# A change to a kernel

A Trainium2 kernel in raw Bass. Each change is traced through the code before it is run; then its result is given, and at the end why.

## The inputs

From the reference program:

~~~python
D_MODEL = 1024
BATCH = 1
SEQ = 512
DEPTH = 1
HEAD_DIM = 128
MIX_WIDTH = D_MODEL
GDN_WIDTH = MIX_WIDTH // 2
RET_WIDTH = MIX_WIDTH - GDN_WIDTH
GDN_HEADS = GDN_WIDTH // HEAD_DIM
RET_HEADS = RET_WIDTH // HEAD_DIM
SHORT_CONV = 4
FFN_CONV = 3
D_FF = ((8 * D_MODEL // 3 + 255) // 256) * 256
CHUNK = 64
RET_ROPE_BASE = 10000.0
EPS = 1e-6
IN_SPLITS = (GDN_WIDTH, GDN_WIDTH, GDN_WIDTH, GDN_WIDTH, GDN_HEADS, GDN_HEADS,
             RET_WIDTH, RET_WIDTH, RET_WIDTH, RET_WIDTH)
IN_COLS = 4 * GDN_WIDTH + 2 * GDN_HEADS + 4 * RET_WIDTH
DEPTH_2 = 2
HEAD_DIM_2 = 64
Q_HEADS = 8
KV_HEADS = 2
GROUP = Q_HEADS // KV_HEADS
ATTN_WIDTH = Q_HEADS * HEAD_DIM_2
KV_WIDTH = KV_HEADS * HEAD_DIM_2
WINDOW = 128
BLOCK = 128
POOL_WIDTH = D_MODEL - ATTN_WIDTH
POOL_WINDOWS = (2, 4, 8, 16)
POOL_GROUPS = len(POOL_WINDOWS)
POOL_GC = POOL_WIDTH // POOL_GROUPS
EVEN_IN = ATTN_WIDTH + 2 * KV_WIDTH + ATTN_WIDTH + POOL_WIDTH + POOL_WIDTH
CONV_WIDTH = D_MODEL
CONV_K = 31
def setup_inputs(seed=0):
    out = dict(first_inputs(seed))
    for name, value in second_inputs(seed + 1).items():
        if name != "x":
            out[name + "_2"] = value
    return out
def setup_inputs(seed=0):
    import zlib
    import numpy as np
    out = dict(_drawn_inputs(seed))
    spreads = {}
    factors = {'gdn_norm_w': 4.504, 'mlp_norm_w': 2.939, 'a_sinks_2': 3.802, 'c_ln_b_2': 4.766}
    for name, (base, spread) in spreads.items():
        noise = np.random.default_rng([zlib.crc32(name.encode()), seed]).standard_normal(out[name].shape)
        drawn = base * np.exp(spread * noise) if base else spread * noise
        out[name] = __import__('jax').numpy.asarray(drawn.astype(out[name].dtype))
    for name, factor in factors.items():
        out[name] = (out[name] * factor).astype(out[name].dtype)
    return out
~~~

## The kernel

This version passes the check below. Parts that the changes do not touch are left out, as marked.

~~~python
import math
from contextlib import ExitStack
import numpy as np
import concourse.bass as bass
from concourse import mybir
P = 128
S = 512
D = 1024
KT = D // P
NB = S // P
H = 4
GW = H * P
# ... lines 13 to 31 left out
MUL, ADD, SUB = ALU.mult, ALU.add, ALU.subtract
# ... lines 33 to 66 left out
SILU_AT = {3: [0], 4: [1], 5: [2], 6: [3], 7: [4], 8: [5], 9: [6], 10: [7], 11: [8, 9], 12: [10, 11]}
T_AT = min(LEVEL_AT)
QUADS = (U1, U2, U6, U7)
WIDE = (12, U8, U8 + 4)
def unit_half(n):
    for q in QUADS:
        if 0 <= n - 2 * q < 8:
            return q + (n - 2 * q) % 4, (n - 2 * q) // 4
    return n // 2, n % 2
def halves_when_done(u):
    for q in QUADS:
        if 0 <= u - q < 4:
            return 2 * q + 5 + u - q
    for q in WIDE:
        if 0 <= u - q < 4:
            return 2 * q + 8
    return 2 * u + 2
def wide(u):
    return any(0 <= u - q < 4 for q in WIDE)
def split_when_free(p):
    if p == U5 // 2:
        return 2 * U5 - 7
    return 4 * p - 2 if 2 * (p - 2) in QUADS else 4 * (p - 1)
def m7(n):
    return M7 + n + (1 if n > SHIFT_AFTER else 0)
def squares_before(st):
    return 8 * (st if st < 3 else st - 1)
def group(p):
    return p if 2 * p < U5 else p - U5 // 2 + U4 // 2 + DOWN_GROUPS
def slot(p):
    return group(p) % 2
def loads_of_group(r):
    n = 0
    for q in range(r % 2, r + 1, 2):
        n += 0 if q < 2 else 1 if q == 2 else 3 if group(U6 // 2) <= q < group(U7 // 2) else 2
    return n
def loads_before(p):
    return loads_of_group(group(p))
def down_half(n):
    if not 2 * U4 <= n < 2 * U5:
        return None
    j, r = divmod(n - 2 * U4, DOWN_HALVES)
    if j == 0:
        return 0, FIRST_PAIR[r][0], r
    return j, min(r // 4, 2), r % 4 if r < 8 else r - 8
def build(nc, a, const, out):
    ctx = ExitStack()
    with ctx:
        base = (nc.sbuf_base + 31) // 32 * 32
        def at(name, shape, dt, off):
            return nc.alloc_sbuf_tensor_at(name, shape, dt, offset=base + off)
        def sem(name):
            return ctx.enter_context(nc.semaphore(name))
        RAW = at("raw", [P, 2, KT, 256], F32, 0)
        WH = at("w_hi", [P, 4, 4, P], F32R, 16384)
        WL = at("w_lo", [P, 4, 4, P], F32R, 24576)
        XA = at("x_a", [P, KT, 2, S], F32R, 32768)
        AR = 65536
        G = 204800
        IDENT = at("ident", [P, P], F32, G)
        ONESR = at("ones", [P, P], F32R, G + 512)
        ONES = ONESR[:, :].bitcast(F32)
        RSTD = at("rstd", [P, S], F32, G + 1024)
        ACC = at("acc", [P, S], F32, G + 3072)
        PAR = at("params", [P, NPAR], F32, G + 5120)
        VEC = PAR[:, 0:NVEC]
        GCW = PAR[:, 88:136].rearrange("p (i t) -> p i t", i=4)
        MCW = PAR[:, 136:268].rearrange("p (i t) -> p i t", i=3)
        DCW = PAR[:, 272:520].rearrange("p (i t) -> p i t", i=CK)
        RCOL = at("rstd_col", [P, NB], F32, G + 7200)
        CB = at("const_bias", [P, 4], F32, G + 7232)
        KQ = at("kq", [P, H, 2, S], F32, AR)
        V = at("v", [P, H, S], F32, AR + 16384)
        RV = at("ret_v", [P, H, NB, P], F32, AR + 24576)
        XT = at("x_t", [P, KT, S], F32, AR + 16384)
        GT = at("gates", [P, 8, S], F32, AR + 32768)
        M = at("m", [P, NB * H, P], F32, AR + 32768)
        T = at("t", [P, NB * H, P], F32, AR + 40960)
        GUH = at("decay_steps_hi", [P, NB * H, P], F32R, AR + 40960)
        GUL = at("decay_steps_lo", [P, NB * H, P], F32R, AR + 32768)
        TT = at("tt", [P, NB * H, P], F32, AR + 49152)
        QKT = at("qkt", [P, NB * H, P], F32, AR + 57344)
        GRAM = at("k_gram", [P, NB * H, P], F32, AR + 57344)
        DIAG = at("k_gram_diagonal", [P, NB * H, P], F32, AR + 65536)
        QSQ = at("q_sq_and_o_sq", [P, H, S], F32, AR + 112640)
        EB = at("eb", [P, NB * H, P], F32, AR + 65536)
        XZ = at("xz", [P, NB, H, P], F32, AR + 73728)
        LB = at("lb", [P, NB * H, P], F32, AR + 73728)
        RR = at("rr", [P, H, S], F32, AR + 73728)
        VB = at("vb", [P, H, P], F32, AR + 81920)
        KD = at("kd", [P, H, P], F32, AR + 86016)
        UU = at("uu", [P, H, P], F32, AR + 90112)
        QD = at("qd", [P, H, P], F32, AR + 92160)
        ST8 = at("state", [P, H, P], F32, AR + 94208)
        CS = at("cos_sin", [P, 2, S], F32, AR + 96256)
        DR = at("ret_decay", [P, H, S], F32, AR + 100352)
        RQ = at("rq", [P, 2, S], F32, AR + 108544)
        RK = at("rk", [P, 2, S], F32, AR + 112640)
        RS = at("ret_s", [P, NB, P], F32, AR + 116736)
        RKT = at("ret_k_by_token", [P, 3, P], F32, AR + 118784)
        RST = at("ret_state", [P, 3, P], F32, AR + 120320)
        RQX = at("ret_q_decayed", [P, 2, 3, P], F32, AR + 121856)
        SC = at("scratch", [P, 4, S], F32, AR + 124960)
        MASK = at("masks", [P, 3 * P + 6 * 64], F32, AR + 133152)
        AB = at("ab", [16, S], F32, AR + 136224)
        ABR = at("ab_raw", [P, KT, 8], F32, AR + 138272)
        SM = at("small", [P, 12, 16], F32, G + 7264)
        ABW = at("ab_hi_lo", [P, KT, 16], F32R, AR + 116736)
        ABT = SM[:, 0:2, :].rearrange("p a b -> p (a b)").rearrange("p (c e) -> p c e", e=8)
        UPPER = MASK[:, 0:P]
        LOWER = MASK[:, P:2 * P]
        BLOCK = MASK[:, 2 * P:3 * P]
        EYEB = MASK[:, 3 * P:3 * P + BK]
        BLOCK32 = MASK[:, 3 * P + BK:3 * P + BK + 32]
        DQ = at("blocks_cut", [P, NB * H, 32], F32, AR + 73728)
        DH = at("blocks_half", [P, NB * H, 16], F32, AR + 73728 + 2048)
        DB = at("blocks", [P, NB * H, BK], F32, AR + 73728 + 3072)
        XD = at("blocks_inv", [P, NB * H, BK], F32, AR + 73728 + 4096)
        XS = at("row_spread", [P, NB * H, BK], F32, AR + 73728 + 5120)
        XP = at("row_product", [P, NB * H, BK], F32, AR + 73728 + 6144)
        GG = SM[:, 2, :]
        SMR = at("small_r", [P, 12, 16], F32R, G + 7264)
        GGH = SMR[:, 5, :]
        GGL = SMR[:, 4, :]
        BETA = SM[:, 3, :]
        RKN = SM[:, 0, :]
        VBETA = SM[:, 1, :]
        KBETA = SM[:, 9, :]
        KSSQ = SM[:, 10, :]
        GC = SM[:, 4, :]
        EGC = SM[:, 5, :]
        BEN = SM[:, 6, :]
        KDC = SM[:, 7, :]
        SPR = SM[:, 8, :]
        SPM = SM[:, 9, :]
        SPB = SM[:, 10, :]
        ALD = SM[:, 11, 0:8]
        RES = at("res", [P, KT, S], F32, AR)
        XB = at("x_b", [P, KT, 2, S], F32R, AR + 16384)
        ACTS = at("mlp_act", [P, FT, 2, S], F32R, AR + 49152)
        XT2 = at("x_t2", [P, KT, S], F32, AR + 96256)
        SQ2 = at("sq2", [P, 2, S], F32, AR + 69632)
        XS2 = at("x_sums2", [P, 4, 2, 256], F32R, 32768 + 24576)
        XS3 = at("x_sums3", [P, 4, 2, 256], F32R, AR + 28672)
        XS4 = at("x_sums4", [P, 4, 2, 256], F32R, AR + 36864)
        XSUM = (ACTS[:, 0:4, :, 256:512], XS2[:, :, :, :], XS3[:, :, :, :], XS4[:, :, :, :])
        WSUM = at("w_sums", [P, 2, 4, P], F32, AR + 45056)
        XF = at("x_sums_f", [P, 5, 4, 256], F32, 32768)
        YSUM = at("y_sums", [P, 2, 256], F32, AR + 26624)
        CF = at("conv_f", [P, 4, S], F32, 32768 + 8256)
        PRODF = at("prod_f", [P, 2, S], F32, 32768 + 16448)
        SQ4B = at("sq4b", [P, 2, S], F32, AR + 16384)
        SQW = at("sq_weighted", [P, 2, S], F32, AR + 20480)
        ACCW = at("acc_weighted", [P, S], F32, AR + 24576)
        RFIN = at("rstd_final", [P, S], F32, AR + 26624)
        A3 = AR + 49152
        QS = at("q_s", [P, 4, S], F32, A3)
        KS = at("k_s", [P, S], F32, A3 + 8192)
        VS = at("v_s", [P, NB, P], F32, A3 + 10240)
        GA = at("ga", [P, 4, S], F32, A3 + 12288)
        GB = at("gb", [P, 4, S], F32, A3 + 20480)
        PL = at("pooled", [P, 4, S], F32, A3 + 28672)
        ALI = at("alibi", [P, QH, 256], F32, A3 + 36864)
        SB = at("scores", [P, 2, 4, 256], F32, A3 + 45056)
        PTS = at("probs_t", [P, 4, 2, P], F32, A3 + 53248)
        MIXF = at("mix_f", [P, 8, S], F32, A3 + 57344)
        PW = at("pool_w", [P, 4, P], F32, A3 + 73728)
        UPD = at("u_pad", [P, 3, S + 16], F32, A3 + 75776)
        ITAB = at("inv_cnt", [P, 4, 16], F32, A3 + 82112)
        AS = at("att_small", [P, 8, 8], F32, A3 + 82368)
# ... lines 237 to 256 left out
        PS = ctx.enter_context(nc.psum_tensor("ps", [P, 8, S], F32))
        MX = PS[:, 4:8, :]
# ... lines 259 to 292 left out
        g_copied, kssq_ready, rk_ready = sem("k_gram_copied"), sem("k_ssq_ready"), sem("k_1_over_norm")
        gu_ready, osq_added = sem("gu_ready"), sem("o_and_q_squares_added")
        gc_filled, gc_ready, lb_ready = sem("gc_filled"), sem("gc_ready"), sem("lb_ready")
        gcb_filled, eb_ready, x1_ready = sem("gcb_filled"), sem("eb_ready"), sem("x1_ready")
# ... lines 297 to 521 left out
        def _(gp):
            def split_lo(n, later=0):
                gp.wait_ge(w_hi, later + n + 1)
                nc.gpsimd.tensor_tensor(ring_half(WL, n), raw_half(n), f32(ring_half(WH, n)), SUB) \
# ... lines 526 to 530 left out
            nc.gpsimd.memset(CB[:, 0:1], EPS).then_inc(ones_ready, 1)
            nc.gpsimd.memset(CB[:, 1:2], EPS * EPS * P).then_inc(ones_ready, 1)
            nc.gpsimd.memset(CB[:, 2:3], 1.0).then_inc(ones_ready, 1)
            for k in range(KT):
# ... lines 535 to 538 left out
                ins = nc.gpsimd.tensor_tensor(first_ring(WL, k), first_raw(k), f32(first_ring(WH, k)), SUB)
# ... lines 540 to 570 left out
            def tap_parts_made():
# ... lines 572 to 582 left out
                nc.gpsimd.tensor_tensor(DCWL[:, 1:32, :], DCW[:, :, :], f32(DCWH[:, 1:32, :]), SUB) \
# ... lines 584 to 620 left out
        def _(act):
# ... lines 622 to 626 left out
            def step(ins):
                steps[0] += 1
                ins.then_inc(achain, 1)
                act.wait_ge(achain, steps[0])
# ... lines 631 to 660 left out
            def operand_hi(src, dst, scale):
                nc.scalar.activation(dst, src, ACT.Copy, scale=scale).then_inc(op_hi, 1)
# ... lines 663 to 669 left out
            def rstd(st, out=RSTD[:, :], summed=PS[:, 7, :]):
                act.wait_ge(stat_filled, st + 1)
                step(nc.scalar.activation(RSTD[:, :], summed, ACT.Ln, bias=CB[:, 0:1], scale=1.0 / D))
                nc.scalar.activation(out, RSTD[:, :], ACT.Exp, scale=-0.5).then_inc(rstd_ready, 1)
# ... lines 674 to 704 left out
                d = KQ[:, u % 4, u // 4, :] if u < 8 else V[:, u - 8, :]
                nc.scalar.activation(d, d, ACT.Silu).then_inc(silu_done, 1)
            def values(c):
                act.wait_ge(tok_filled, 2 * c + 2)
                for h in range(H):
                    nc.scalar.activation(VB[:, h, :], PS[:, 5, h * P:(h + 1) * P], ACT.Copy,
                                         scale=VBETA[:, 4 * c + h:4 * c + h + 1]).then_inc(tokv_ready, 1)
            def new_values(c):
                act.wait_ge(u_filled, c + 1)
                nc.scalar.activation(UU[:, :, :], PS[:, 7, :].rearrange("p (h v) -> p h v", h=H), ACT.Copy) \
                    .then_inc(u_ready, 1)
            def outputs(c):
                act.wait_ge(so_filled, 2 * c + 1)
                nc.scalar.activation(KQ[:, :, 1, c * P:(c + 1) * P],
                                     PS[:, 6, :].rearrange("p (h i) -> p h i", h=H), ACT.Copy) \
                    .then_inc(o_ready, 1)
            def output_squares(c, n):
                act.wait_ge(op_src, 4)
                act.wait_ge(o_ready, c + n)
                nc.scalar.activation(RR[:, :, c * P:(c + n) * P], KQ[:, :, 1, c * P:(c + n) * P], ACT.Square) \
                    .then_inc(rsq_ready, 1)
            def ret_out(h):
                act.wait_ge(dr_in, 16)
                act.wait_ge(rk_filled, RK_FILLED0 + 2 * h + 1)
                nc.scalar.activation(RKT[:, :, :].rearrange("p j d -> p (j d)"), PS[:, 4, 0:3 * P], ACT.Copy,
                                     scale=DR[:, h, 2 * P:2 * P + 1]).then_inc(rk_copied, 1)
                act.wait_ge(rk_filled, RK_FILLED0 + 2 * h + 2)
                nc.scalar.activation(RST[:, 0, :], PS[:, 7, 0:P], ACT.Copy).then_inc(rk_copied, 1)
                act.wait_ge(ro_filled, h + 1)
                nc.scalar.activation(RV[:, h, :, :].rearrange("p b i -> p (b i)"), PS[:, 6, :], ACT.Copy) \
                    .then_inc(ro_ready, 1)
            def ret_values():
                act.wait_ge(rcol_ready, 1)
                act.wait_ge(bank_free, 12)
                for b in range(NB):
                    if b < NB - 1:
                        act.wait_ge(rv_done, b + 1)
                    else:
                        act.wait_ge(half_done, halves_when_done(15))
                    nc.scalar.activation(RV[:, :, b, :], PS[:, b, :].rearrange("p (h d) -> p h d", h=H),
                                         ACT.Copy, scale=RCOL[:, b:b + 1]).then_inc(bank_free, 1)
            def copy_blocks():
                act.wait_ge(c2_in, 64)
                act.wait_ge(m_ready, 1)
                for r in range(0, P, 32):
                    nc.scalar.activation(DQ[r:r + 32, :, :], M[r:r + 32, :, r:r + 32], ACT.Copy) \
                        .then_inc(blocks_cut, 1)
                nc.scalar.activation(XD[:, :, :], EYEB.unsqueeze(1).broadcast_to([P, 16, BK]), ACT.Copy) \
                    .then_inc(blocks_cut, 1)
            def ret_norm(r):
                table(LN_EXP_SET)
                act.wait_ge(rssq_filled, r + 1)
                rr = RR[:, 2 * r:2 * r + 2, :]
                step(nc.scalar.activation(rr, MX[:, 0:2, :], ACT.Ln, bias=CB[:, 0:1], scale=1.0 / P))
                nc.scalar.activation(rr, rr, ACT.Exp, scale=-0.5).then_inc(rr_ready, 1)
            def ret_operand(h):
                act.wait_ge(op_src, h + 1)
                operand_hi(RV[:, h, :, :].rearrange("p b i -> p (b i)"), XA[:, h, 0, :], 1.0)
            for u in range(U1, U2):
                if u != 14:
                    if u == 15:
                        ret_values()
                    else:
                        split_first(u)
                    if u == 16:
                        copy_blocks()
                    if u == 26:
                        new_values(0)
                    split_second(u)
                for i in SILU_AT.get(u, ()):
                    tile_silu(i)
                if u == 12:
                    act.wait_ge(silu_done, 8)
                    table(LN_EXP_SET)
                    act.wait_ge(sp_in, 1)
                    step(nc.scalar.activation(SPM, SPM, ACT.Exp))
                    step(nc.scalar.activation(SPM, SPM, ACT.Ln, bias=CB[:, 2:3]))
                    step(nc.scalar.activation(ALD[:, 0:4], ALD[:, 0:4], ACT.Exp))
                    nc.scalar.activation(SPB, SPB, ACT.Exp, scale=-1.0).then_inc(sp_done, 1)
                    act.wait_ge(g_filled, 1)
# ... lines 785 to 798 stand in the diff
                    act.wait_ge(dmm_ready, 1)
                    nc.scalar.activation(T[:, :, :], T[:, :, :], ACT.Exp).then_inc(dexp, 1)
                    act.wait_ge(dmm_ready, 2)
                    nc.scalar.activation(M[:, :, :], M[:, :, :], ACT.Exp, scale=-1.0).then_inc(dexp, 1)
                if u in RET_GAP:
                    ret_out(RET_GAP.index(u))
                if u == 24:
                    values(0)
                if u == 25:
                    act.wait_ge(ro_ready, 4)
                    nc.scalar.activation(RR[:, :, :], RV[:, :, :, :].rearrange("p h b i -> p h (b i)"),
                                         ACT.Square).then_inc(rsq_ready, 1)
                    ret_norm(0)
                    act.wait_ge(ro_filled, 4)
                    act.wait_ge(qk_filled, 1)
                    nc.scalar.activation(QSQ[:, :, :], KQ[:, :, 1, :], ACT.Square, scale=P * EPS ** 0.5) \
                        .then_inc(rsq_ready, 1)
                if u == 26:
                    values(1)
                    outputs(0)
                if u == 27:
                    ret_norm(1)
                if u == 28:
                    new_values(1)
                    values(2)
                    outputs(1)
                if u == 29:
                    act.wait_ge(bank_free, M1 + 28)
                    nc.scalar.activation(GT[:, 0:4, :], GT[:, 0:4, :], ACT.Silu).then_inc(gate_done, 1)
                if u == 30:
                    new_values(2)
                    values(3)
                    outputs(2)
                if u == 31:
                    output_squares(0, 3)
                    act.wait_ge(half_done, 2 * U2 - 1)
                    ret_operand(0)
                    ret_operand(1)
                    new_values(3)
                    ret_operand(2)
                    ret_operand(3)
                    outputs(3)
                    output_squares(3, 1)
                    act.wait_ge(bank_free, M1 + 32)
                    nc.scalar.activation(GT[:, 4:8, :], GT[:, 4:8, :], ACT.Silu).then_inc(gate_done, 1)
            table(LN_EXP_SET)
            split_hi(2 * U2 + 2)
            split_hi(2 * U2 + 3)
            def head_rstd(h):
                act.wait_ge(rssq_filled, 2 + h + 1)
                step(nc.scalar.activation(RR[:, h, :], MX[:, h, :], ACT.Ln, bias=CB[:, 1:2], scale=1.0 / P))
                nc.scalar.activation(RR[:, h, :], RR[:, h, :], ACT.Exp, scale=-0.5).then_inc(rr_ready, 1)
            def head_operand(h):
                act.wait_ge(op_src, 4 + h + 1)
                operand_hi(KQ[:, h, 1, :], XA[:, 4 + h, 0, :], 1.0)
            head_rstd(0)
            head_rstd(1)
            split_hi(2 * U2 + 4)
            head_operand(0)
            split_hi(2 * U2 + 5)
            head_rstd(2)
            head_operand(1)
            head_rstd(3)
            split_hi(2 * U2 + 6)
            head_operand(2)
            split_hi(2 * U2 + 7)
            head_operand(3)
            def from_residual(k):
                act.wait_ge(bank_free, M2 + k + 1)
                operand_hi(RES[:, k, :], XB[:, k, 0, :], vec("mlp_norm_w", k))
                square(1, k, RES[:, k, :], SQ2[:, k % 2, :])
            for u in range(U2, U3):
                k = u - U2
                splits(u)
                if k >= 1:
                    from_residual(k - 1)
            from_residual(KT - 1)
            split_hi(2 * U3 + 3)
            stat(1)
            table(SILU_SET)
# ... lines 879 to 900 left out
            def from_down(k):
# ... lines 902 to 906 left out
                nc.scalar.activation(SQW[:, k % 2, :], RES[:, k, :], ACT.Square, scale=vec("final_norm_w", k)) \
# ... lines 908 to 929 left out
            def final_rstd():
                table(LN_EXP_SET)
                act.wait_ge(stat_filled, 3)
                step(nc.scalar.activation(RFIN[:, :], PS[:, 7, :], ACT.Ln, bias=CB[:, 0:1], scale=1.0 / D))
                nc.scalar.activation(RFIN[:, :], RFIN[:, :], ACT.Exp, scale=-0.5).then_inc(rstd_ready, 1)
            def pre0_deviation():
                act.wait_ge(pre0_mean, 1)
                step(nc.scalar.activation(RSTD[:, :], ACCW[:, :], ACT.Ln, bias=CB[:, 0:1]))
                nc.scalar.activation(RSTD[:, :], RSTD[:, :], ACT.Exp, scale=-0.5).then_inc(pre0_rstd, 1)
            def probs(j):
                act.wait_ge(sc_ready, j + 1)
                lo = P if j < 2 else 0
                for t in range(4):
                    nc.scalar.activation(SB[:, j % 2, t, lo:256], SB[:, j % 2, t, lo:256], ACT.Exp,
                                         bias=AS[:, 1, t:t + 1], accum_out=AS[:, 2, t:t + 1]) \
                        .then_inc(p_exp, 1)
                nc.scalar.activation(AS[:, 3, 0:4], AS[:, 3, 0:4], ACT.Exp).then_inc(p_exp, 1)
            for u in range(U5, U6):
# ... lines 948 to 976 left out
                if j == 9:
# ... lines 978 to 980 left out
                    for g in range(4):
                        nc.scalar.activation(PL[:, g, :], MX[:, g, :], ACT.Copy,
                                             scale=vec("pool_scale", g)).then_inc(py_taken, 1)
# ... lines 984 to 1065 left out
            def ln_tile(k):
                act.wait_ge(ln_in, k + 1)
                nc.scalar.activation(CV[:, k, :], CV[:, k, :], ACT.Silu, bias=vec("ln_b", k),
                                     scale=vec("ln_g", k)).then_inc(ln_done, 1)
# ... lines 1070 to 1072 left out
            for n in range(24):
# ... lines 1074 to 1078 left out
                if n >= 4:
                    if n - 1 < 16 and n % 2 == 0:
                        gated(n // 2 - 1)
                    if n == SUMS_AFTER + 1:
                        act.wait_ge(lnsum_filled, 1)
                        nc.scalar.activation(ACC[:, :], OFFSUM, ACT.Square, scale=1.0 / D).then_inc(mean_squared, 1)
                    if n - 1 >= 16:
                        gate_silu(n - 1)
                if n == SUMS_AFTER + 1:
                    table(LN_EXP_SET)
                    act.wait_ge(var_ready, 1)
                    step(nc.scalar.activation(LOGVAR, ACC[:, :], ACT.Ln, bias=CB[:, 0:1]))
                    nc.scalar.activation(RLN, LOGVAR, ACT.Exp, scale=-0.5).then_inc(rstd_ready, 1)
# ... lines 1092 to 1132 left out
            def deviation(b):
                act.wait_ge(yss_ready, 1)
                act.wait_ge(ysq_done, NB + b + 1)
                nc.scalar.activation(AS[:, 2, b:b + 1], AS[:, 0, 4 + b:5 + b], ACT.Sqrt, bias=AS[:, 1, b:b + 1],
                                     scale=1.0 / D).then_inc(ysd_ready, 1)
# ... lines 1138 to 1154 left out
        def _(dve):
# ... lines 1156 to 1158 left out
            def step(ins):
                steps[0] += 1
                ins.then_inc(dchain, 1)
                dve.wait_ge(dchain, steps[0] if late[0] is None else late[0] + steps[0])
            def tile_done(u):
                dve.wait_ge(half_done, halves_when_done(u))
            def operand_lo(f, src, dst_lo, dst_hi, scale=1.0):
                dve.wait_ge(op_hi, f + 1)
                v.scalar_tensor_tensor(out=dst_lo, in0=src, scalar=scale, in1=f32(dst_hi), op0=MUL, op1=SUB) \
# ... lines 1168 to 1176 left out
            MX16 = MX.rearrange("p b (h i) -> p (b h) i", h=H)
            def lastdim(ap):
                return ap.unsqueeze(2).broadcast_to([P, 16, P])
# ... lines 1180 to 1219 left out
            def level(l):
# ... lines 1221 to 1235 left out
                for c in range(NB):
                    dve.wait_ge(txp_filled, n + c + 1)
                    u_ = half(TT[0:i1, 4 * c:4 * c + 4, :], 1)
                    v.tensor_tensor(u_, u_, part(4 + c, 256), SUB).then_inc(upd_done, 1)
            def level_by_halves(l):
# ... lines 1241 to 1247 left out
                for c in range(NB):
                    dve.wait_ge(txp_filled, n + c + 1)
                    for r in (slice(0, 64), slice(64, P)):
                        u_ = TT[r, 4 * c:4 * c + 4, r].rearrange("p h (b two s) -> p h b two s", two=2, s=s) \
                            [:, :, :, 1, :]
                        ins = v.tensor_tensor(u_, u_, PS[r, 4 + c, 256:256 + P]
                                              .rearrange("p (h b s) -> p h b s", h=H, s=s), SUB)
                    ins.then_inc(upd_done, 1)
            def inverse_transposed():
                dve.wait_ge(t2_ready, 1)
                for c in range(NB):
                    v.transpose(TT[:, 4 * c:4 * c + 4, :], T[:, 4 * c:4 * c + 4, :]).then_inc(tt_ready, 1)
            def level_blocks(l):
                dve.wait_ge(upd_done, 4 * (l - FIRST_LEVEL))
                if l == 3:
                    for c in range(NB):
                        v.transpose(T[:, 4 * c:4 * c + 4, :], TT[:, 4 * c:4 * c + 4, :]).then_inc(t_taken, 1)
                if l == 4:
                    for r in (slice(0, 32), slice(64, 96)):
                        v.transpose(T[r, :, r], TT[r, :, r]).then_inc(t_taken, 1)
                if l == 5:
                    lo, hi = slice(0, 32), slice(32, 64)
                    v.transpose(T[hi, :, lo], TT[lo, :, hi]).then_inc(t_taken, 1)
                    v.transpose(T[hi, :, hi], TT[hi, :, hi]).then_inc(t_taken, 1)
            def by_block(ap):
                return ap.rearrange("p (b c) -> p b c", c=BK).unsqueeze(1).broadcast_to([P, 16, P // BK, BK])
            def cut_blocks():
# ... lines 1275 to 1279 left out
                step(v.tensor_tensor(XD[:, :, 0:1], XD[:, :, 0:1], DB[:, :, 0:1], SUB))
            def eliminate(k):
# ... lines 1282 to 1287 left out
                step(v.tensor_tensor(XD[:, :, 0:w], XD[:, :, 0:w], XP[:, :, 0:w], SUB))
            def ret_scores(h):
                if h == 0:
                    dve.wait_ge(dr_in, 16)
                dve.wait_ge(rs_filled, 4 * h + 4)
                for c in (0, 2):
                    v.tensor_tensor(RS[:, c:c + 2, :], PS[:, 5, c * P:(c + 2) * P].rearrange("p (c i) -> p c i", c=2),
                                    DR[:, h, 0:P].unsqueeze(1).broadcast_to([P, 2, P]), MUL).then_inc(rs_ready, 2)
                dve.wait_ge(rk_filled, RK_FILLED0 + 2 * h + 2)
                dve.wait_ge(rk_copied, RK_COPIED0 + 2 * h + 2)
                for c in (1, 2):
                    if c == 2:
                        dve.wait_ge(rs_ready, 6 * h + 5)
                    v.scalar_tensor_tensor(out=RST[:, c, :], in0=RST[:, c - 1, :],
                                           scalar=float((1.0 - 2.0 ** (-5 - h)) ** P),
                                           in1=PS[:, 7, c * P:(c + 1) * P], op0=MUL, op1=ADD).then_inc(rs_ready, 1)
            def keys(c):
                kt = PS[:, 4, :].rearrange("p (h d) -> p h d", h=H)
                dve.wait_ge(tok_filled, 2 * c + 1)
                if c > 0:
                    state(c - 1)
                v.tensor_tensor(KD[:, :, :], kt, KDC[:, 4 * c:4 * c + 4].unsqueeze(2)
                                .broadcast_to([P, H, P]), MUL).then_inc(tokk_ready, 1)
                if c > 0:
                    v.tensor_tensor(QD[:, :, :], KQ[:, :, 1, c * P:(c + 1) * P],
                                    EB[:, 4 * c:4 * c + 4, :], MUL).then_inc(qd_ready, 1)
            def state(c):
                dve.wait_ge(so_filled, 2 * c + 2)
                for h in range(H):
                    ps = PS[:, 7, h * P:(h + 1) * P]
                    if c == 0:
                        ins = v.tensor_copy(ST8[:, h, :], ps)
                    else:
                        ins = v.scalar_tensor_tensor(out=ST8[:, h, :], in0=ST8[:, h, :],
                                                     scalar=EB[:, 4 * c + h, P - 1:P], in1=ps,
                                                     op0=MUL, op1=ADD)
                ins.then_inc(s_ready, 1)
            def corrected(c):
                dve.wait_ge(tokv_ready, 4 * (c + 1))
                dve.wait_ge(ks_filled, c)
                for h in range(H):
                    ins = v.scalar_tensor_tensor(out=VB[:, h, :], in0=PS[:, 6, h * P:(h + 1) * P],
                                                 scalar=BEN[:, 4 * c + h:4 * c + h + 1], in1=VB[:, h, :],
                                                 op0=MUL, op1=ADD)
                ins.then_inc(vb_corrected, 1)
            def add_output_squares(c, n):
                dve.wait_ge(rsq_ready, 3 if c == 0 else 4)
                q = QSQ[:, :, c * P:(c + n) * P]
                v.tensor_tensor(q, q, RR[:, :, c * P:(c + n) * P], ADD).then_inc(osq_added, 1)
            for u in range(U1, U2):
                if u == 4:
                    dve.wait_ge(ab_filled, 1)
                    v.tensor_tensor(AB[:, :], PS[0:16, 7, :], RSTD[0:16, :], MUL).then_inc(ab_rows, 1)
                if u == 8:
                    dve.wait_ge(abt_filled, 1)
                    dve.wait_ge(c2_in, 64)
                    abt = PS[:, 7, 0:64].rearrange("p (c two e) -> p c two e", two=2, e=8)
                    step(v.tensor_copy(ABT, abt[:, :, 0, :]))
                    step(v.tensor_tensor(ABT, ABT, abt[:, :, 1, :], ADD))
                    v.tensor_copy(RCOL[:, :], PS[:, 6, 0:NB]).then_inc(rcol_ready, 1)
                    spm, spr, spb = (x.rearrange("p (c h) -> p c h", h=H) for x in (SPM, SPR, SPB))
                    step(v.tensor_tensor(spr, ABT[:, :, 0:4],
                                         ALD[:, 4:8].unsqueeze(1).broadcast_to([P, NB, H]), ADD))
                    step(v.scalar_tensor_tensor(out=SPM, in0=SPR, scalar=-1.0, in1=SPR, op0=MUL, op1=ALU.min))
                    step(v.tensor_scalar(SPR, SPR, 0.0, None, ALU.max))
                    v.tensor_copy(spb, ABT[:, :, 4:8]).then_inc(sp_in, 1)
                if u == 12:
                    dve.wait_ge(sp_done, 1)
                    gg = GG.rearrange("p (c h) -> p c h", h=H)
                    spr = SPR.rearrange("p (c h) -> p c h", h=H)
                    step(v.tensor_tensor(SPR, SPR, SPM, ADD))
                    step(v.scalar_tensor_tensor(out=gg, in0=spr, scalar=-1.0,
                                                in1=ALD[:, 0:4].unsqueeze(1).broadcast_to([P, NB, H]),
                                                op0=MUL, op1=MUL))
                    step(v.tensor_scalar(SPB, SPB, 1.0, None, ADD))
                    step(v.reciprocal(BETA, SPB))
                    step(v.tensor_copy(GGH, GG))
                    step(v.tensor_tensor(GGL, GG, f32(GGH), SUB))
                    v.tensor_tensor(GUH[:, :, :], UPPER.unsqueeze(1).broadcast_to([P, 16, P]), lastdim(f32(GGH)),
                                    MUL).then_inc(gu_ready, 1)
                    v.tensor_tensor(GUL[:, :, :], UPPER.unsqueeze(1).broadcast_to([P, 16, P]), lastdim(f32(GGL)),
                                    MUL).then_inc(gu_ready, 1)
# ... lines 1370 to 1389 stand in the diff
                if u == 14:
                    dve.wait_ge(dexp, 1)
                    v.tensor_tensor(T[:, :, :], T[:, :, :], UPPER.unsqueeze(1).broadcast_to([P, 16, P]), MUL) \
                        .then_inc(dt_ready, 1)
                    dve.wait_ge(lb_ready, 1)
                    dve.wait_ge(dexp, 2)
                    step(v.tensor_tensor(M[:, :, :], M[:, :, :], LB[:, :, :], MUL))
                    v.tensor_tensor(M[:, :, :], GRAM[:, :, :], M[:, :, :], MUL).then_inc(m_ready, 1)
                if u == 16:
                    dve.wait_ge(m_ready, 1)
                    dve.wait_ge(dt_ready, 1)
                    v.tensor_copy(KDC.unsqueeze(2), T[:, :, P - 1:P])
                    dve.wait_ge(qk_filled, 1)
                    v.tensor_tensor(QKT[:, :, :], MX16, T[:, :, :], MUL).then_inc(qkt_ready, 1)
                    cut_blocks()
                    tile_done(16)
                    rotate_first(16)
                    for k in range(1, BK - 1):
                        eliminate(k)
                    dve.wait_ge(qkt_ready, 1)
                    v.tensor_tensor(T[:, :, :].rearrange("p a (b c) -> p a b c", c=BK),
                                    XD[:, :, :].unsqueeze(2).broadcast_to([P, 16, P // BK, BK]),
                                    by_block(BLOCK), MUL).then_inc(t2_ready, 1)
                if u in LEVEL_AT:
                    level(LEVEL_AT[u])
                if u in RET_GAP:
                    ret_scores(RET_GAP.index(u))
                if u + 1 in LEVEL_AT and u in LEVEL_AT:
                    level_blocks(LEVEL_AT[u + 1])
                if u in (24, 26, 28, 30):
                    keys((u - 24) // 2)
                if u == 31:
                    corrected(3)
                    add_output_squares(0, 3)
                    for h in range(H):
                        operand_lo(8 + h, RV[:, h, :, :].rearrange("p b i -> p (b i)"), XA[:, h, 1, :],
                                   XA[:, h, 0, :])
                if not 12 <= u < 16 and not 17 <= u < 24:
                    tile_done(u)
                if u == 0:
                    dve.wait_ge(rstd_ready, 1)
                if u < 12:
                    conv_tile(u)
                elif u < 16:
                    pass
                elif u < 24:
                    if u == 19:
                        inverse_transposed()
                    for n in ROTATED_AT.get(u, ()):
                        tile_done(n)
                        if n > 16 and (n, u) != (21, 23):
                            rotate_first(n)
                        if (n, u) != (21, 22):
                            rotate_second(n)
                else:
                    v.tensor_tensor(GT[:, u - 24, :], PS[:, u % 4, :], RSTD[:, :], MUL).then_inc(bank_free, 1)
                if u == 1:
                    dve.wait_ge(ab_in, 16)
                    v.tensor_copy(ABW[:, :, 0:8], ABR[:, :, :]).then_inc(ab_split, 1)
                    dve.wait_ge(ab_split, 1)
                    v.tensor_tensor(ABW[:, :, 8:16], ABR[:, :, :], f32(ABW[:, :, 0:8]), SUB).then_inc(ab_split, 1)
                if u in (27, 29):
                    corrected((u - 25) // 2)
                if u == 29:
                    dve.wait_ge(rr_ready, 2)
                    for h in range(H):
                        o = RV[:, h, :, :].rearrange("p b i -> p (b i)")
                        step(v.tensor_tensor(o, o, RR[:, h, :], MUL))
                        if h == 0:
                            dve.wait_ge(gate_done, 1)
                        v.tensor_tensor(o, o, GT[:, h, :], MUL).then_inc(op_src, 1)
            add_output_squares(3, 1)
            dve.wait_ge(gate_done, 2)
            for h in range(H):
                o = KQ[:, h, 1, :]
                v.scalar_tensor_tensor(out=o, in0=o, scalar=vec("gdn_norm_w"), in1=GT[:, 4 + h, :],
                                       op0=MUL, op1=MUL).then_inc(head_gated, 1)
            for h in range(H + 1):
                if h < H:
                    dve.wait_ge(rr_ready, 2 + h + 1)
# ... lines 1470 to 1490 left out
            with dve.Fori(0, 11) as i:
# ... lines 1492 to 1511 left out
                for j in range(2):
# ... lines 1513 to 1515 left out
                    v.tensor_tensor(act_lo, PRODF[:, j, :], f32(act_hi), SUB).then_inc(ff_lo, 1)
# ... lines 1517 to 1522 left out
            def x_sum_lo(i):
                dve.wait_ge(xsum_hi, i + 1)
                v.tensor_tensor(XSUM[i][:, :, 1, :], XF[:, (1, 4, 2, 0)[i], :, :], f32(XSUM[i][:, :, 0, :]), SUB) \
                    .then_inc(xsum_lo, 1)
            def w_sums(j):
# ... lines 1528 to 1533 left out
                v.tensor_tensor(WSUM[:, 1, :, :], WSUM[:, 0, :, :], w11, SUB).then_inc(wsum_ready, 1)
                v.tensor_tensor(w21, w11, w21, SUB).then_inc(wsum_ready, 1)
            def last_w_sum(j):
# ... lines 1537 to 1539 left out
                v.tensor_tensor(WSUM[:, 0, :, :], RAW[:, g % 2, 4:8, 0:P], WSUM[:, 1, :, :], SUB) \
# ... lines 1541 to 1562 left out
            step(v.tensor_tensor(XF[:, 2, :, :], XF[:, 3, :, :], XF[:, 1, :, :], SUB))
            v.tensor_tensor(XF[:, 1, :, :], XF[:, 1, :, :], XF[:, 0, :, :], SUB).then_inc(xsum_f, 1)
            dve.wait_ge(xsum_f, 1)
            v.tensor_tensor(XF[:, 4, :, :], XF[:, 3, :, :], XF[:, 1, :, :], SUB).then_inc(xsum_f, 1)
# ... lines 1567 to 1570 left out
            v.tensor_tensor(XF[:, 0, :, :], XF[:, 0, :, :], XF[:, 4, :, :], SUB).then_inc(xsum_f, 1)
# ... lines 1572 to 1598 left out
            def scores(j):
# ... lines 1600 to 1609 left out
                step(v.tensor_tensor(AS[:, 3, 0:4], sink, AS[:, 0, 0:4], SUB))
# ... lines 1611 to 1619 left out
            def pool(g):
# ... lines 1621 to 1626 left out
                step(v.scalar_tensor_tensor(out=PL[:, g, :], in0=src[:, 16:], scalar=0.5 ** (g + 1),
                                            in1=UPD[:, 0, 16:], op0=MUL, op1=SUB))
                step(v.tensor_tensor(src[:, 16:32], src[:, 16:32], ITAB[:, g, :], MUL))
                v.tensor_tensor(PL[:, g, 0:16], src[:, 16:32], UPD[:, 0, 16:32], SUB).then_inc(pool_ready, 1)
# ... lines 1631 to 1706 left out
            def glu(k):
# ... lines 1708 to 1719 left out
                v.tensor_tensor(GL[:, k % 2, HEAD:], GLU[:, k % 2, :], f32(GH[:, k % 2, HEAD:]), SUB) \
# ... lines 1721 to 1737 left out
            def center(k):
                dve.wait_ge(dchain, steps[0])
                dve.wait_ge(cv_ready, k + 1)
                v.scalar_tensor_tensor(out=CV[:, k, :], in0=CV[:, k, :], scalar=vec("dw_b", k), in1=MEAN,
                                       op0=ADD, op1=SUB).then_inc(centered, 1)
# ... lines 1743 to 1754 left out
            def ln_statistics():
                dve.wait_ge(lnsum_filled, 2)
                dve.wait_ge(mean_squared, 1)
                step(v.scalar_tensor_tensor(out=ACC[:, :], in0=PS[:, 6, :], scalar=1.0 / D, in1=ACC[:, :],
                                            op0=MUL, op1=SUB))
# ... lines 1760 to 1852 left out
        def _(pe):
# ... lines 1854 to 2102 left out
            def level(l):
# ... lines 2104 to 2108 left out
                for c in range(NB):
# ... lines 2110 to 2118 left out
                    for h in range(H):
                        a_ = 4 * c + h
                        if l == 5:
                            ins = mm(PS[0:64, 4 + c, h * 64:(h + 1) * 64], M[64:P, a_, 0:64],
                                     half(TT[64:P, a_, :], 1), start=True, stop=True)
                        else:
                            for r in halves:
                                ins = mm(PS[r, 4 + c, h * 32:(h + 1) * 32], M[r, a_, r],
                                         half(TT[r, a_, r], 1), start=True, stop=True)
# ... lines 2128 to 2156 left out
            def new_values(c):
# ... lines 2158 to 2161 left out
                for h in range(H):
                    ins = mm(PS[:, 7, h * P:(h + 1) * P], TT[:, 4 * c + h, :], VB[:, h, :], start=True, stop=True)
# ... lines 2164 to 2190 left out
            for u in range(U1, U2):
# ... lines 2192 to 2228 left out
                if u == 13:
                    pe.wait_ge(g_copied, 1)
                    pe.wait_ge(gu_ready, 2)
                    mm(PS[:, 4, 0:16], UPPER, GG, start=True, stop=True).then_inc(gc_filled, 1)
                    for c in (1, 2, 3, 0):
                        if c == 0:
                            pe.wait_ge(gc_ready, 1)
# ... lines 2236 to 2240 left out
                if u == 14:
                    pe.wait_ge(x1_ready, 1)
                    pe.wait_ge(eb_ready, 2)
# ... lines 2244 to 2526 left out
~~~

## The check

Each version is built for the chip and then run in the instruction-level simulator with its race detector on. The run must end, and the outputs must be finite and agree with the reference within bounds. A version can fail by a data race, a semaphore race, a deadlock, NaN or inf, wrong values, a read of memory that it has not written, or a refusal by the build. The simulator fills memory that was never written with NaN and refuses most reads of bytes that still belong to an earlier tile.

## Change 1, to the kernel above

~~~diff
--- before.py
+++ after.py
@@ -785,14 +785,14 @@
                     nc.scalar.activation(GRAM[:, :, :].rearrange("p a i -> p (a i)"),
                                          MX.rearrange("p b s -> p (b s)"), ACT.Copy).then_inc(g_copied, 1)
                 if u == 13:
-                    act.wait_ge(kssq_ready, 1)
-                    step(nc.scalar.activation(RKN, KSSQ, ACT.Ln, bias=CB[:, 0:1]))
-                    nc.scalar.activation(RKN, RKN, ACT.Exp, scale=-0.5).then_inc(rk_ready, 1)
                     act.wait_ge(gc_ready, 1)
                     nc.scalar.activation(EGC, GC, ACT.Exp).then_inc(eb_ready, 1)
                     act.wait_ge(gcb_filled, 1)
                     nc.scalar.activation(EB[:, :, :].rearrange("p a i -> p (a i)"),
                                          MX.rearrange("p b s -> p (b s)"), ACT.Exp).then_inc(eb_ready, 1)
+                    act.wait_ge(kssq_ready, 1)
+                    step(nc.scalar.activation(RKN, KSSQ, ACT.Ln, bias=CB[:, 0:1]))
+                    nc.scalar.activation(RKN, RKN, ACT.Exp, scale=-0.5).then_inc(rk_ready, 1)
                     split_hi(31)
                     split_hi(32)
                     split_hi(33)
@@ -1370,20 +1370,20 @@
                     dve.wait_ge(g_copied, 1)
                     step(v.tensor_tensor(DIAG[:, :, :], GRAM[:, :, :],
                                          IDENT[:, :].unsqueeze(1).broadcast_to([P, 16, P]), MUL))
+                    dve.wait_ge(gc_filled, 1)
+                    v.tensor_copy(GC, PS[:, 4, 0:16]).then_inc(gc_ready, 1)
                     v.tensor_reduce(KSSQ, DIAG[:, :, :], AX.X, ADD).then_inc(kssq_ready, 1)
                 if u == 13:
-                    dve.wait_ge(gc_filled, 1)
-                    v.tensor_copy(GC, PS[:, 4, 0:16]).then_inc(gc_ready, 1)
                     v.tensor_tensor(CS[:, 0, :], CS[:, 0, :], RSTD[:, :], MUL)
                     step(v.tensor_tensor(CS[:, 1, :], CS[:, 1, :], RSTD[:, :], MUL))
+                    dve.wait_ge(eb_ready, 2)
+                    dve.wait_ge(gc_ready, 1)
+                    v.tensor_tensor(TT[:, :, :], MX16, lastdim(GC), SUB).then_inc(x1_ready, 1)
                     dve.wait_ge(rk_ready, 1)
                     step(v.tensor_tensor(VBETA, BETA, RKN, MUL))
                     v.tensor_tensor(KBETA, VBETA, RKN, MUL).then_inc(gb_ready, 1)
                     dve.wait_ge(gb_ready, 1)
-                    dve.wait_ge(eb_ready, 1)
                     step(v.scalar_tensor_tensor(out=BEN, in0=KBETA, scalar=-1.0, in1=EGC, op0=MUL, op1=MUL))
-                    dve.wait_ge(eb_ready, 2)
-                    v.tensor_tensor(TT[:, :, :], MX16, lastdim(GC), SUB).then_inc(x1_ready, 1)
                     dve.wait_ge(x1_ready, 1)
                     v.tensor_scalar(T[:, :, :], TT[:, :, :], 0.0, None, ALU.min).then_inc(dmm_ready, 1)
                     v.tensor_scalar(M[:, :, :], TT[:, :, :], 0.0, None, ALU.max).then_inc(dmm_ready, 1)
~~~

### Trace

1. Hunks in order.
 - ACT u == 13: the `kssq_ready` wait and the two RKN activations (SM row 0) move below the EGC (row 5) and EB writes. Touched: KSSQ row 10, GC row 4, banks 4-7, `gc_ready`, `gcb_filled`, `eb_ready`, `rk_ready`.
 - DVE u == 12: the `gc_filled` wait and GC copy (PS bank 4, columns 0:16) now stand between the DIAG step and the KSSQ reduce.
 - DVE u == 13: the TT subtraction (banks 4-7, GC, `x1_ready`) moves above the VBETA/KBETA/BEN work. `wait_ge(gc_ready, 1)` is new, and `wait_ge(eb_ready, 1)` is gone.

2. Can DVE hang on the earlier `wait_ge(gc_filled, 1)`? PE at u == 13 waits `g_copied` >= 1 and `gu_ready` >= 2, then issues the `UPPER, GG` matmul. `g_copied` comes from ACT's GRAM copy, and both `gu_ready` increments precede this point on DVE. DVE does no tile work at u 12 to 15: `tile_done` is skipped and the branch is `pass`. None of the printed conditions on `gc_filled` needs KSSQ, so no cycle appears.

3. Does the earlier GC copy damage GGL, which is also row 4? GGL is last read by the GUL product. That product precedes the DIAG operation on the same queue, and DIAG is followed by `step`, which waits `dchain`. A wait on a later DVE operation's completion stands between them, with VectorE strict FIFO. EGC over GGH in row 5 waits `gc_ready`, so it follows GUH too. Row 4 and row 5 hold up.

4. What does ACT now know when it writes EB? Its waits are `gc_ready` >= 1, then `gcb_filled` >= 1. `gc_ready` is incremented by `v.tensor_copy(GC, PS[:, 4, 0:16])`. In the new DVE order that copy comes before `v.tensor_reduce(KSSQ, DIAG[:, :, :], AX.X, ADD)`. So `gc_ready` = 1 says that DIAG has been written, but not that the reduce has read it.

5. Byte ranges: EB is `[P, 16, P]` F32 at AR + 65536, so 16 * 128 * 4 = 8192 bytes, up to AR + 73728. DIAG has the same shape at AR + 65536. The two ranges coincide byte for byte. ACT writes through EB what DVE is still to read through DIAG.

6. Does `gcb_filled` close this? PE issues the broadcast groups for c in (1, 2, 3, 0). Before c = 0 it waits `gc_ready` >= 1, which protects bank 4, from which GC is copied. The printed waits before that are `g_copied` and `gu_ready`, all satisfied before the reduce. Lines 2236 to 2240 are left out and are not guessed at; no printed PE wait names `kssq_ready`. On the printed lines, the chain GC copy, `gc_ready`, PE c = 0, `gcb_filled`, EB activation runs beside the reduce.

7. Could timing hide it? The reduce covers 16 * 128 = 2048 elements. The Trainium skill's VectorE page gives `tensor_reduce` only the 1x mode, about one element per cycle at 0.96 GHz, so over 2 us. The EGC activation on 16 columns is a few hundred ns, and the last broadcast group is short. Overlap is plausible, and even without it no semaphore edge orders the read before the write. In the old order ACT's `wait_ge(kssq_ready, 1)` preceded EB and supplied exactly that edge; now it follows EB.

8. The moved TT subtraction: DVE waits `eb_ready` >= 2, so ACT has finished reading banks 4-7 and PE has finished filling them. The new `gc_ready` wait covers GC's same-engine read-after-write. BEN needs EGC, the first `eb_ready` increment, and the earlier wait for 2 includes it. `dve.wait_ge(rk_ready, 1)` waits on ACT work placed after EB, and ACT needs only the already issued reduce there. This part neither races nor hangs.

9. T and M overwrite GUH and GUL. PE has read both by `gcb_filled`, and `eb_ready` 2 follows that. `x1_ready` now fires before KBETA exists; PE at u == 14 waits `x1_ready` and `eb_ready` 2, and whether its later left-out lines also wait `gb_ready` cannot be told. That stays a second, unproved exposure.

10. Weighing: the certain fault in the printed lines is the EB write over DIAG with the reduce unordered, met at u == 12/13 before any output exists. Wrong KSSQ values could result too, but the detector should report the unordered pair first. The forecast is a data race between ACT's EB activation and DVE's DIAG reduce.

Verdict before the run: it fails with a data race (chance of passing: 4 in 100).

### Result

The version failed with a data race.

~~~text
RaceCondition: Single-core race (core 0)
WRITE(eb_74) without proper synchronization with prior op READ(k_gram_diagonal_72) which is DVE instruction #98, but this WRITE is only synchronized with DVE instructions through #97.
Prior Instruction I-2860 : DVE TensorReduce out=[dt.float32@small_95_set+160:[[192, 128], [1, 16]]] in=[dt.float32@k_gram_diagonal_72_set:[[2048, 128], [128, 16], [1, 128]]] op=AluOpType.add axis=AxisListType.X  update:S[k_ssq_ready]++1
Current Instruction I-1208 : ACT Activation wait:S[gcb_filled]>=1 out=[dt.float32@eb_74_set:[[2048, 128], [1, 2048]]] in=[dt.float32@ps_set+2048:[[4096, 128], [1, 2048]], 0, 1, 0] func=ActivationFunctionType.Exp  update:S[eb_ready]++1
~~~

## Trying a fix

Steps 4 to 6 found this fault: `eb_74` is EB, written by I-1208 behind `gcb_filled` over the bytes of `k_gram_diagonal_72`, DIAG, which I-2860, DVE instruction #98, reads. The synchronization reaches only #97. The repair needs `kssq_ready` before EB again, with RKN still behind EB.

~~~diff
--- before.py
+++ after.py
@@ -788,8 +788,8 @@
                     act.wait_ge(gc_ready, 1)
                     nc.scalar.activation(EGC, GC, ACT.Exp).then_inc(eb_ready, 1)
+                    act.wait_ge(kssq_ready, 1)
                     act.wait_ge(gcb_filled, 1)
                     nc.scalar.activation(EB[:, :, :].rearrange("p a i -> p (a i)"),
                                          MX.rearrange("p b s -> p (b s)"), ACT.Exp).then_inc(eb_ready, 1)
-                    act.wait_ge(kssq_ready, 1)
                     step(nc.scalar.activation(RKN, KSSQ, ACT.Ln, bias=CB[:, 0:1]))
                     nc.scalar.activation(RKN, RKN, ACT.Exp, scale=-0.5).then_inc(rk_ready, 1)
~~~

EB now waits for the completed reduce, and the RKN activations stay behind that wait on the same queue. The reduce follows the GC copy on DVE and needs nothing from EB, so no cycle arises. The remaining risk is PE at u == 14: `x1_ready` no longer implies KBETA. A separate wait on `gb_ready` is likely among the left-out lines, because KBETA has its own semaphore, so a pass is expected. Chance of passing: 84 in 100.

The patched version passed the check.

The pass confirms that the wait on `kssq_ready` orders the reduce before `EB` and opens no deadlock (not run on a chip). It cures the fault. The RKN activations stay behind `EB`, but `EB` can no longer overlap the reduce. The forecast's separate `gb_ready` wait is a guess at left-out lines: `dve.wait_ge(gb_ready, 1)` alone already uses that semaphore. The pass shows no race there, not which line orders it.

## Why change 1 failed

The rule, from the Trainium skill's architecture overview, is that engines run in parallel and synchronize only through semaphores. Before the change, `act.wait_ge(kssq_ready, 1)` stood above the `EB` write and kept it behind the last read of `DIAG`. There was a second edge: the old `GC` copy followed the reduce on DVE, so ACT's wait on `gc_ready` covered the reduce too. The change took both away, and the patch restores the first. Without either edge a chip could overwrite `DIAG` during the reduce and spoil `KSSQ` (not run).

The trace in hindsight. The forecast was right, and by the true cause. Steps 4 and 5 decided it, and they hold. Step 7 names only the `kssq_ready` edge of the old order; moving that wait alone would have left `gc_ready` behind the reduce, so the moved `GC` copy of step 4 was needed for the race as well.

Step 6 left lines 2236 to 2240 open; the message settles that no edge there covers the reduce. Step 9's "PE has read both by `gcb_filled`" rested on those same left-out lines, and step 7's "the last broadcast group is short" was a guess. Step 9's doubt, `x1_ready` firing before `KBETA` exists, is left as it was by the patched version, and the check found no fault in it.

To carry over. When a semaphore-signalling instruction is moved ahead of another on its engine, or a wait is moved below an access, work out which instructions the remaining waits still cover. Then check by byte offset whether an access in SBUF that lost its order shares bytes with one on another engine that it can now overlap, where at least one of the two is a write; in PSUM check by bank and quadrant instead, two reads included.
